# A change to a kernel

A Trainium2 kernel in raw Bass. Each change is traced through the code before it is run; then its result is given, and at the end why.

## The inputs

From the reference program:

~~~python
D_MODEL = 1024
BATCH = 1
SEQ = 512
DEPTH = 1
HEAD_DIM = 64
N_HEADS_A = 8
N_KV_A = 2
N_HEADS_B = 8
N_KV_B = 2
WIDTH_A = N_HEADS_A * HEAD_DIM
WIDTH_B = N_HEADS_B * HEAD_DIM
MIX_WIDTH = WIDTH_A + WIDTH_B
Q_BLOCK = 128
WINDOW = 128
GRID_W = 64
ROPE_THETA = 10000.0
EPS = 1e-6
D_FF = ((8 * D_MODEL + 3 * 256 - 1) // (3 * 256)) * 256
IN_COLS = (N_HEADS_A + 2 * N_KV_A + N_HEADS_B + 2 * N_KV_B) * HEAD_DIM
SPLITS = tuple(int(s) for s in np.cumsum([WIDTH_A, N_KV_A * HEAD_DIM, N_KV_A * HEAD_DIM,
                                           WIDTH_B, N_KV_B * HEAD_DIM])[:])
CHUNK = 64
MIX_WIDTH_2 = D_MODEL
ATTN_WIDTH = MIX_WIDTH_2 // 2
N_HEADS = 8
HEAD_DIM_2 = ATTN_WIDTH // N_HEADS
POOL_WIDTH = MIX_WIDTH_2 - ATTN_WIDTH
POOL_WINDOWS = (2, 4, 8, 16)
N_POOL_GROUPS = len(POOL_WINDOWS)
POOL_GROUP = POOL_WIDTH // N_POOL_GROUPS
IN_WIDTH = 3 * ATTN_WIDTH + N_HEADS + POOL_WIDTH
D_FF_2 = -(-(8 * D_MODEL) // (3 * 256)) * 256
def setup_inputs(seed=0):
    out = dict(first_inputs(seed))
    for name, value in second_inputs(seed + 1).items():
        if name != "x":
            out[name + "_2"] = value
    return out
def setup_inputs(seed=0):
    import zlib
    import numpy as np
    out = dict(_drawn_inputs(seed))
    spreads = {}
    factors = {'sink_b': 8.0}
    for name, (base, spread) in spreads.items():
        noise = np.random.default_rng([zlib.crc32(name.encode()), seed]).standard_normal(out[name].shape)
        drawn = base * np.exp(spread * noise) if base else spread * noise
        out[name] = __import__('jax').numpy.asarray(drawn.astype(out[name].dtype))
    for name, factor in factors.items():
        out[name] = (out[name] * factor).astype(out[name].dtype)
    return out
~~~

## The kernel

This version passes the check below. Parts that the changes do not touch are left out, as marked.

~~~python
import concourse.bass as bass
from concourse import mybir
from contextlib import ExitStack
F32 = mybir.dt.float32
F32R = mybir.dt.float32r
ALU = mybir.AluOpType
ACT = mybir.ActivationFunctionType
AX = mybir.AxisListType
D, S, NT, KD = 1024, 512, 4, 8
HD = 64
FC = 22
EPS = 1e-6
NEG = -1e30
SBUF0 = 16512
O_XN, O_GR, O_ID, O_IDR, O_SM = 0, 16384, 24576, 25088, 25600
O_RAW, RAW_N, RAW_B = 27648, 3, 4160
O_SPL, SPL_N, SPL_B = O_RAW + RAW_N * RAW_B, 4, 8320
O_H = O_SPL + SPL_N * SPL_B
O_Z = O_H + 32768
Z_B = 212832 - O_Z
C_GMIX, C_GN, C_PS, C_SINK, C_BF, C_SEL, C_M, C_QG, C_KG, C_N = 0, 8, 16, 20, 28, 36, 44, 52, 116, 184
class Sem:
    def __init__(self, name, handle):
        self.name, self.handle, self.n = name, handle, 0
class Queue:
    def __init__(self):
        self.items, self.seen, self.sem = [], {}, None
    def wait(self, *after):
        for t in after:
            if t is None:
                continue
            if isinstance(t, list):
                self.wait(*t)
                continue
            sem, n = t
            if self.seen.get(sem.name, 0) < n:
                self.seen[sem.name] = n
                self.items.append((None, sem.handle, n))
    def __call__(self, fn, *after):
        self.wait(*after)
        self.sem.n += 1
        self.items.append((fn, self.sem.handle, 1))
        return (self.sem, self.sem.n)
    def quiet(self, fn, *after):
        self.wait(*after)
        self.items.append((fn, None, 0))
    def dma(self, out, in_, sem, *after):
        self.wait(*after)
        sem.n += 16
        self.items.append((lambda e: e.dma_start(out, in_), sem.handle, 16))
        return (sem, sem.n)
    def last(self):
        return (self.sem, self.sem.n) if self.sem.n else None
    def run(self, eng):
        for fn, sem, n in self.items:
            if fn is None:
                eng.wait_ge(sem, n)
            elif sem is None:
                fn(eng)
            else:
                fn(eng).then_inc(sem, n)
class Slots:
    def __init__(self, slots):
        self.free = [(s, []) for s in slots]
    def take(self):
        return self.free.pop(0)
    def give(self, slot, *tokens):
        self.free.append((slot, list(tokens)))
def build_kernel(nc, a, out, stop=None, dump=None):
    ctx = ExitStack()
    def at(name, shape, dtype, off):
        return nc.alloc_sbuf_tensor_at(name, shape, dtype, offset=SBUF0 + off)
    def sem(name):
        return Sem(name, ctx.enter_context(nc.semaphore(name)))
    with ctx:
        sp, pe, dve, act, pool = Queue(), Queue(), Queue(), Queue(), Queue()
        queues = dict(pe=pe, dve=dve, act=act, pool=pool)
        def phase(name):
            for k, q in queues.items():
                q.sem = sem(f"{k}_{name}")
        marks = {}
        def now():
            return [q.last() for q in queues.values()]
        XN = at("XN", [128, NT, D], F32, O_XN)
        GR = at("GR", [128, 2, D], F32, O_GR)
        IDF = at("IDF", [128, 128], F32, O_ID)
        IDR = at("IDR", [128, 128], F32R, O_IDR)
        SMC = at("SMC", [128, C_N], F32, O_SM)
        WRK = at("WRK", [128, 512 - C_N], F32, O_SM + 4 * C_N)
        RAW = at("RAW", [128, RAW_N, RAW_B // 4], F32, O_RAW)
        SPL = at("SPL", [128, SPL_N, 2, SPL_B // 8], F32R, O_SPL)
        HT = at("HT", [128, KD, 2, S], F32R, O_H)
        def z(name, shape, dtype, off):
            n = 4
            for s in shape[1:]:
                n *= s
            assert off % 32 == 0 and off + n <= Z_B, (name, off, n, Z_B)
            return at(name, shape, dtype, O_Z + off)
        PS = ctx.enter_context(nc.psum_tensor("PS", [128, 8 * 512], F32))
        def bank(b, n=512, o=0):
            return PS[:, b * 512 + o:b * 512 + o + n]
        banks = Slots(range(8))
        wcol = [0]
        def work(n):
            c = wcol[0]
            wcol[0] += n
            assert wcol[0] <= 512 - C_N, wcol
            return WRK[:, c:c + n]
        def f(x):
            return x.bitcast(F32)
        def mm(out_, lhsT, rhs, start, stop):
            return lambda e: e.matmul(out_, lhsT, rhs, start=start, stop=stop, skip_group_check=True)
        def mm3(out_, l, r, start, stop, after=(), signal=False):
            (lh, ll), (rh, rl) = l, r
            pe.quiet(mm(out_, lh, rh, start, False), *after)
            pe.quiet(mm(out_, lh, rl, False, False))
            last = mm(out_, ll, rh, False, stop)
            return pe(last) if signal else pe.quiet(last)
        def a_copy(o, i, *after, scale=None):
            if scale is None:
                return act(lambda e: e.activation(o, i, ACT.Copy), *after)
            return act(lambda e: e.activation(o, i, ACT.Copy, scale=scale), *after)
        def a_fn(o, i, func, *after, **kw):
            return act(lambda e: e.activation(o, i, func, **kw), *after)
        def tt(q, o, x, y, op, *after):
            return q(lambda e: e.tensor_tensor(o, x, y, op), *after)
        def ts(q, o, x, s1, s2, op0, op1, *after):
            if s2 is None:
                return q(lambda e: e.tensor_scalar(o, x, s1, None, op0), *after)
            return q(lambda e: e.tensor_scalar(o, x, s1, s2, op0, op1), *after)
        def stt(o, x, s, y, op0, op1, *after):
            return dve(lambda e: e.scalar_tensor_tensor(o, x, s, y, op0, op1), *after)
        def copy(q, o, i, *after):
            return q(lambda e: e.tensor_copy(o, i), *after)
        def zero(q, o, *after):
            return q(lambda e: e.memset(o.bitcast(F32), 0.0), *after)
        o_sem = [sem(f"out{i}") for i in range(2 * NT)]
        def finish(loc=None):
            if loc is not None:
                for n, (name, ap) in enumerate(dump.items()):
                    sp.dma(out[name], ap(loc), o_sem[n], now())
            for s in o_sem:
                sp.wait((s, s.n))
            with nc.Block() as block:
                block.sync(sp.run)
                block.tensor(pe.run)
                block.vector(dve.run)
                block.scalar(act.run)
                block.gpsimd(pool.run)
        class Slot:
            def __init__(self, hi, lo, free=None):
                self.hi, self.lo, self.free, self.busy = hi, lo, free, False
        ring = [Slot(SPL[:, n, 0, :], SPL[:, n, 1, :]) for n in range(SPL_N)]
        units, turn_of = [], [0]
        def plan(src, n, slots=None):
            first = len(units)
            for i in range(src.shape[0]):
                if slots is None:
                    slot = ring[turn_of[0] % SPL_N]
                    turn_of[0] += 1
                else:
                    slot = slots[i]
                units.append((src[i], n, slot))
            return first
# ... lines 165 to 167 left out
        def w_load():
            i = wstate["load"]
            if i >= len(units):
                return
            wstate["load"] += 1
            src, n, _ = units[i]
            r = i % RAW_N
            loaded[i] = sp.dma(RAW[:, r, 0:n], src, raw_sem[r], raw_free[r])
# ... lines 176 to 191 left out
        def w_pieces(n_parts=4):
            u = {}
            def hi_():
                i = wstate["split"]
                assert i < len(units) and not units[i][2].busy and not wstate.get("open")
                wstate["split"], wstate["open"] = i + 1, True
                _, n, slot = units[i]
                slot.busy = True
                raw = RAW[:, i % RAW_N, 0:n]
                u.update(i=i, n=n, slot=slot, raw=raw, t=[a_copy(slot.hi[:, 0:n], raw, loaded[i], slot.free)])
            def lo_(p):
                w = u["n"] // n_parts
                c, slot = slice(p * w, (p + 1) * w), u["slot"]
                u["t"].append(tt(pool, slot.lo[:, c], u["raw"][:, c], f(slot.hi[:, c]), ALU.subtract,
                                 loaded[u["i"]], u["t"][0], slot.free))
                if p == n_parts - 1:
                    raw_free[u["i"] % RAW_N] = ready[u["i"]] = u["t"]
                    wstate["open"] = False
                    w_load()
            return [hi_] + [lambda p=p: lo_(p) for p in range(n_parts)]
        def w_get(i):
            while wstate["split"] <= i:
                assert w_split(), (i, wstate)
            return (units[i][2].hi, units[i][2].lo), ready[i]
        def w_done(i, tok, pump=True):
            units[i][2].busy, units[i][2].free = False, tok
            if pump:
                w_split()
        Z_QB, Z_KA, Z_KB, Z_VA, Z_VB, Z_QA = 0, 16384, 24576, 32768, 43008, 53248
        Z_PT, Z_P, Z_MSK, Z_SQ = 69632, 94208, 102400, 103936
        Z_XD, Z_ED = 8192, 40960
        XO = [z(f"XO{n}", [128, 2, 1024], F32R, o) for n, o in enumerate((Z_QA, Z_QA + 8192, Z_KA, Z_VA))]
        XD = [z(f"XD{n}", [128, 2, 1024], F32R, Z_XD + 8192 * n) for n in range(4)]
# ... lines 225 to 227 left out
        U_IN = plan(a["w1a"], 512)
        plan(a["w1"], 1024)
        U_OUT = plan(a["wo1"][0:4], 1024)
        plan(a["wo1"][4:8], 1024, xo)
        U_GU = plan(a["wgu1"], 1024)
        def plan_down(w):
            first = plan(w[0:14], 1024)
            plan(w[14:18], 1024, xd)
            plan(w[18:22], 1024)
            return first
        U_DN = plan_down(a["wd1"])
        U_FU = plan(a["wfu"], 1040)
        U_V = plan(a["wv"], 1024)
        U_QK = plan(a["wqk"], 1024)
        U_BAND = plan(a["band"], 1024)
        U_WP = plan(a["wpool"], 512)
# ... lines 244 to 246 left out
        def cut(pair, o, n):
            return pair[0][:, o:o + n], pair[1][:, o:o + n]
        def ht(k, o, n):
            return HT[:, k, 0, o:o + n], HT[:, k, 1, o:o + n]
        phase("p1")
        XT = z("XT", [128, KD, S], F32, Z_PT)
# ... lines 253 to 257 left out
        def load_xt(n, ks):
            t = sp.dma(XT[:, ks, :], a["xT"][:, ks, :], xt_sem[n])
            for k in range(ks.start, ks.stop):
                t_xt[k] = t
# ... lines 262 to 269 left out
        QA = z("QA", [128, 8, S], F32R, Z_QA)
        QB = z("QB", [128, 8, S], F32R, Z_QB)
        QBf = z("QBf", [128, 8, S], F32, Z_QB)
        KA = z("KA", [128, 2, 2, S], F32R, Z_KA)
        KB = z("KB", [128, 2, 2, S], F32R, Z_KB)
        VA = z("VA", [128, NT, 2, 320], F32R, Z_VA)
        VB = z("VB", [128, NT, 2, 320], F32R, Z_VB)
        MSK = z("MSK", [128, 384], F32, Z_MSK)
        SQ = z("SQ", [128, S], F32, Z_SQ)
        TABA = z("TABA", [128, 2, NT, HD], F32, 86016)
        TG = z("TG", [128, 4, NT, HD], F32, 88064)
        TMP = [z("TMP0", [128, 3, S], F32, 92160), z("TMP1", [128, 3, S], F32, Z_PT),
               z("TMP2", [128, 3, S], F32, Z_PT + 6144)]
        ST = [z("ST0", [128, 8, 128], F32R, 98304), z("ST1", [128, 8, 128], F32R, Z_PT + 12288)]
        STB = at("STB", [128, 8, 128], F32R, O_H + 6 * 4096)
        TABB = at("TABB", [128, 2, NT, HD], F32, O_GR + 4096)
        TB2 = at("TB2", [128, S], F32, O_GR + 6144)
        JUNK = GR[:, 0, :]
        MH = work(8)
        ONE = work(2)
        t_mh = pool(lambda e: e.memset(MH, -0.5))
        t_one = pool(lambda e: e.memset(ONE, 1.0))
        t_zv = [zero(pool, VA[:, :, :, :]), zero(pool, VB[:, :, :, :])]
        def rsqrt(o, x, n, *after):
            return tt(pool, o, x, MH[:, 0:n], ALU.pow, t_mh, *after)
# ... lines 295 to 327 left out
        def project(u0, sizes, n, outs, b_free, toks):
            def chunk(u, k, o, end):
# ... lines 330 to 339 left out
                else:
                    for i in range(NT):
                        t = mm3(outs[i], ht(k, i * 128, 128), w, False, last, after=[t_ht[k], t_w],
                                signal=last or (i == NT - 1 and end))
                        if last:
                            toks[i] = t
# ... lines 346 to 354 left out
        for _, after in tmp.free[1:] + stage.free[1:]:
# ... lines 356 to 387 left out
        def tile(i):
            return slice(i * 128, (i + 1) * 128)
        t_va, t_ka, t_vb, t_kb, t_qa, t_qb = ([None] * NT for _ in range(6))
        b1 = [banks.take() for _ in range(NT)]
        t_c1 = [None] * NT
        for k, part in enumerate(project(U_IN, (1, 1, 2, 2, 2), 512, [bank(b) for b, _ in b1],
                                         [fr for _, fr in b1], t_c1)):
            part()
            if k in (0, 1, 3, 5):
                w_split()
        kv_part = {}
        def kv_norm():
# ... lines 400 to 402 left out
            T, KR = TMP[s], TMP[s2][:, 0:2, :].rearrange("p a (i n) -> p (a i) n", n=256)
# ... lines 404 to 417 left out
            def rope(x, t_x, tab, t_tab_, dst, cs):
                t1 = tt(pool, v2(per[1]), v2(x), cs[0].unsqueeze(2).to_broadcast([128, NT, 2, HD]), ALU.mult, t_x,
                        t_tab_)
                t2 = [tt(dve, v2(per[2])[:, :, :, o:o + 32], v2(x)[:, :, :, 32 - o:64 - o],
                         cs[1][:, :, o:o + 32].unsqueeze(2).to_broadcast([128, NT, 2, 32]), ALU.mult, t_x, t_tab_)
                      for o in (0, 32)]
                return tt(dve, dst, per[1], per[2], ALU.add, t1, t2)
# ... lines 425 to 430 left out
        def kv(i, t_read):
            b = b1[i][0]
            rxi = rx[:, i:i + 1]
            tv = []
            for V, o, zt in ((VA, 128, t_zv[0]), (VB, 384, t_zv[1])):
                dst = V[:, i, 0, 64:320].rearrange("p (h c) -> p h c", c=128)[:, :, 0:HD]
                tv.append(a_copy(dst, heads(bank(b, 128, o)), t_read, zt, t_rx, scale=rxi))
            for V, o, th, out_ in ((VA, 128, tv[0], t_va), (VB, 384, tv[1], t_vb)):
                dst = lambda hl: V[:, i, hl, 64:320].rearrange("p (h c) -> p h c", c=128)[:, :, 0:HD]
                tl = stt(dst(1), heads(bank(b, 128, o)), rxi, f(dst(0)), ALU.mult, ALU.subtract, tv)
                out_[i] = [th, tl]
            banks.give(b, tl)
        def kv_round(i):
            st, t_S = stage.take()
            twice = heads(kv_part["KR"][:, i, :]).unsqueeze(2).to_broadcast([128, 4, 2, HD])
            dst = lambda hl: ST[st][:, :, :].rearrange("p (h s) (c d) -> p h s c d", s=2, d=HD)[:, :, hl, :, :]
            th = a_copy(dst(0), twice, kv_part["r"], t_S)
            tl = tt(dve, dst(1), twice, f(dst(0)), ALU.subtract, th, t_S)
            if i == NT - 1:
                tmp.give(kv_part["s2"], th, tl)
            kv_part[i] = (st, [th, tl])
        def kv_turn(i):
            st, t_s = kv_part[i]
            t, (t_ka[i], t_kb[i]) = turn_halves(ST[st], t_s, [KA[:, :, :, tile(i)].rearrange("p h s t -> p (h s) t"),
                                                              KB[:, :, :, tile(i)].rearrange("p h s t -> p (h s) t")],
                                                (act, act))
            stage.give(st, t)
# ... lines 458 to 484 left out
        def round_heads(R, dst, t_r, t_S):
            th = a_copy(dst[:, :, 0:HD], R, t_r, t_S)
            return [th, tt(dve, dst[:, :, HD:128], R, f(dst[:, :, 0:HD]), ALU.subtract, th, t_S)]
        def q_a_norm(i):
            s, t_T = tmp.take()
            ss, r = work(8), work(8)
            t = a_fn(TMP[s][:, 1, :], bank(b2[i][0]), ACT.Square, t_c2[i], t_T)
            t = dve(lambda e: e.tensor_reduce(ss, heads(TMP[s][:, 1, :]), AX.X, ALU.add), t)
            t = ts(dve, ss, ss, ex64[:, i:i + 1], None, ALU.add, None, t, t_ex64)
            qa_part[i] = (s, r, rsqrt(r, ss, 8, t))
        def q_a_rope(i):
            s, r, t_r8 = qa_part[i]
            QN, T1, T2 = (TMP[s][:, n, :] for n in range(3))
            t_qn = tt(dve, heads(QN), heads(bank(b2[i][0])), r.unsqueeze(2).to_broadcast([128, 8, HD]), ALU.mult, t_r8)
            banks.give(b2[i][0], t_qn)
            cg = TG[:, 0, i, :].unsqueeze(1).to_broadcast([128, 8, HD])
            sg = TG[:, 1, i, :].rearrange("p (t d) -> p t d", t=2).unsqueeze(1).to_broadcast([128, 8, 2, 32])
            t1 = tt(pool, heads(T1), heads(QN), cg, ALU.mult, t_qn, t_tg)
            t2 = tt(dve, halves(T2), halves(QN)[:, :, ::-1, :], sg, ALU.mult, t_qn, t_tg)
            qa_part[i] = (s, [t1, t2])
        def q_a_round(i):
            s, t12 = qa_part[i]
            st, t_S = stage.take()
            t_r = tt(dve, TMP[s][:, 0, :], TMP[s][:, 1, :], TMP[s][:, 2, :], ALU.add, t12)
            t = round_heads(heads(TMP[s][:, 0, :]), ST[st], t_r, t_S)
            tmp.give(s, t)
            qa_part[i] = (st, t)
        def q_a_turn(i):
            st, t_s = qa_part[i]
            t, t_qa[i] = turn_halves(ST[st], t_s, [QA[:, 0:4, tile(i)], QA[:, 4:8, tile(i)]], (act, dve))
            stage.give(st, t)
        def q_b_raw():
            for i in range(NT):
                t_qb[i] = a_copy(QBf[:, 0:4, tile(i)], bank(b3[i][0]).rearrange("p (c d) -> p c d", d=128),
                                 t_c3[i], t_rx8, scale=rx8[:, i:i + 1])
                banks.give(b3[i][0], t_qb[i])
        q_a_norm(0)
        q_a_norm(1)
# ... lines 523 to 548 left out
        LAG = 3
        def zero_blocks(places, keys, *after):
            out_ = []
            for h in (0, 1):
                ks = [set(keys(2 * h)), set(keys(2 * h + 1))]
                js = sorted(ks[0] | ks[1])
                for q in (0, 1):
                    for j in js:
                        if j not in ks[q]:
                            out_ += [zero(pool, x[:, :, j - js[0], q * 128:(q + 1) * 128], *after) for x in places[h]]
            return out_
        def attend(unit, P, fill):
            n_units = len(unit)
            st = [dict() for _ in unit]
            ot = {}
            def span(kind, h):
                ks = [j for i in (2 * h, 2 * h + 1) for j in kind["keys"](i)]
                return min(ks), max(ks) + 1
            def step_scores(u):
                kind, p, h, e, i = unit[u]
                mask, sink = kind.get("mask"), kind.get("sink")
                d = st[u]
                n = 128 * len(kind["keys"](i))
                b, free = banks.take()
                t_s = kind["scores"](p, e, i, bank(b, n), free)
                (cols, cfree), (ps, pfree) = ring5.take(), p_slots.take()
                nm, den, rd = (cols[:, c:c + 1] for c in range(3))
                pt = P[:, ps, 0:n]
                if sink is not None:
                    t_sk = copy(pool, P[:, ps, n:n + 1], sink(2 * p + e), pfree, t_nsink)
                if mask is None:
                    t_m = dve(lambda e_: e_.tensor_reduce(nm, bank(b, n), AX.X, ALU.max, negate=True), t_s, cfree)
                    src = bank(b, n)
                else:
                    m, t_mask = mask(i)
                    init = 3e38 if sink is None else nsink[:, 2 * p + e:2 * p + e + 1]
                    t_m = dve(lambda e_: e_.tensor_tensor_reduce(pt, bank(b, n), m, -1.0, init, ALU.add, ALU.min, nm),
                              t_s, cfree, pfree, t_mask, t_nsink)
                    banks.give(b, t_m)
                    src = pt
                if sink is not None:
                    src, t_m = P[:, ps, 0:n + 1], [t_m, t_sk]
                d.update(cols=cols, ps=ps, pt=pt, n=n, src=src, t_m=t_m, nm=nm, den=den, rd=rd, pfree=pfree, b=b)
            def step_exp(u):
                kind, p, h, e, i = unit[u]
                d = st[u]
                nm, den, src = d["nm"], d["den"], d["src"]
                if kind.get("mask") is None:
                    d["e"] = a_fn(d["pt"], src, ACT.Exp, d["t_m"], d["pfree"], bias=nm, accum_out=den)
                    banks.give(d["b"], d["e"])
                else:
                    d["e"] = a_fn(src, src, ACT.Exp, d["t_m"], bias=nm, scale=-1.0, accum_out=den)
            def step_norm(u):
                d = st[u]
                pt, den, rd = d["pt"], d["den"], d["rd"]
                t_r = dve(lambda e_: e_.reciprocal(rd, den), d["e"])
                d["p"] = pool(lambda e_: e_.tensor_scalar(pt, pt, rd, 1.0, ALU.mult, ALU.mult), t_r, d["e"])
                ring5.give(d["cols"], d["p"])
            def step_turn(u):
                kind, p, h, e, i = unit[u]
                d = st[u]
                ks = kind["keys"](i)
                j0, j1 = span(kind, h)
                if i % 2 == 0:
                    d["pt_slot"] = kind["pt"][h].take()
                else:
                    d["pt_slot"] = st[u - 1]["pt_slot"]
                PT, free = d["pt_slot"]
                b, bfree = banks.take()
                for c in range(len(ks)):
                    fn = (lambda c: lambda e_: e_.transpose(bank(b, 128, c * 128), d["pt"][:, c * 128:(c + 1) * 128],
                                                            IDF[:, :]))(c)
                    if c == len(ks) - 1:
                        t = pe(fn, d["p"], bfree, t_idf)
                    else:
                        pe.quiet(fn, d["p"], bfree, t_idf)
                p_slots.give(d["ps"], t)
                q = (i % 2) * 128
                dst = lambda hl: PT[:, hl, ks[0] - j0:ks[-1] + 1 - j0, q:q + 128]
                blocks = bank(b, d["n"]).rearrange("p (c d) -> p c d", d=128)
                th = a_copy(dst(0), blocks, t, free)
                tl = tt(dve, dst(1), blocks, f(dst(0)), ALU.subtract, th, free)
                banks.give(b, tl)
                d["t"] = [th, tl]
            def step_pv(u, part):
                kind, p, h, e, i = unit[u]
                j0, j1 = span(kind, h)
                PT = st[u]["pt_slot"][0]
                js = list(range(j0, j1))
                cut_ = (len(js) + 1) // 2
                mine = js[:cut_] if part == 0 else js[cut_:]
                if h == 0 and e == 0 and part == 0:
                    ot[0] = banks.take()
                ob, free = ot[0]
                for j in mine:
                    first = h == 0 and e == 0 and j == j0
                    last = j == j1 - 1
                    t = mm3(bank(ob, 256, h * 256), kind["values"](p, e, j),
                            (PT[:, 0, j - j0, :], PT[:, 1, j - j0, :]), first, last and h == 1 and e == 1,
                            after=[free, st[u]["t"], st[u - 1]["t"], kind["t_v"]], signal=last)
                if part == 1:
                    kind["pt"][h].give(PT, t, st[u]["pt_slot"][1])
                    if h == 1 and e == 1:
                        banks.give(ob, *kind["done"](p, bank(ob), t))
            for n in range(n_units + LAG + 3):
                if n < n_units:
                    step_scores(n)
                if 0 <= n - 1 < n_units:
                    step_norm(n - 1)
                for fn in fill.get(n, ()):
                    fn()
                if 0 <= n - LAG < n_units:
                    step_turn(n - LAG)
                if n < n_units:
                    step_exp(n)
                for lag, part in ((LAG + 1, 0), (LAG + 2, 1)):
                    u = n - lag
                    if 0 <= u < n_units and unit[u][4] % 2 == 1:
                        step_pv(u, part)
        def pairs(kind):
            return [(kind, p, h, e, i) for p in range(4) for h in (0, 1) for e in (0, 1) for i in (2 * h, 2 * h + 1)]
        def mt(k):
            return HT[:, k, 0, :], HT[:, k, 1, :]
        t_mt = [None] * 8
        SQSA = at("SQSA", [128, S], F32, O_GR)
        SQSB = z("SQSB", [128, S], F32, Z_VA + 8192)
        def group_norm_chunk(k0, sqs, sq_state, t_free):
            def done(p, ob, t):
                k = k0 + p
                g = SMC[:, C_GN + k:C_GN + k + 1]
                hi, lo = mt(k)
                th = a_copy(hi, ob, t, t_free, scale=g)
                t_sq = a_fn(sqs if p == 0 else SQ[:, :], ob, ACT.Square, t, sq_state["free"], sq_state.get("sq"))
                tl = stt(lo, ob, g, f(hi), ALU.mult, ALU.subtract, th, t_sq, t_free)
                if p == 0:
                    sq_state["t"] = t_sq
                else:
                    sq_state["t"] = sq_state["sq"] = tt(pool, sqs, sqs, SQ[:, :], ALU.add, t_sq, sq_state["t"])
                t_mt[k] = [th, tl]
                return t_sq, tl
            return done
        def group_rstd(r, sqs, sq_state):
            b, free = banks.take()
            for i in range(NT):
                t = pe(mm(bank(b, 1, i), sqs[:, tile(i)], ONE[:, 0:1], i == 0, i == NT - 1), sq_state["t"], free, t_one)
            t = ts(dve, r, bank(b, 4), 1.0 / 512, EPS, ALU.mult, ALU.add, t)
            banks.give(b, t)
            return rsqrt(r, r, 4, t)
        def qk_scores(Q, K, keys, t_q, t_k):
            def scores(p, e, i, o, free):
                ks = keys(i)
                kk = slice(ks[0] * 128, ks[-1] * 128 + 128)
                q = Q[:, 2 * p + e, tile(i)]
                pe.quiet(mm(o, q, K[:, p // 2, 0, kk], True, False), free, t_q[i], [t_k[j] for j in ks])
                return pe(mm(o, q, K[:, p // 2, 1, kk], False, True))
            return scores
        t_tb2, rope_t = [None], {}
        def rope_piece(i, n):
            v = lambda x: x.rearrange("p c (h d) -> p c h d", d=HD)
            tb = TB2[:, :].rearrange("p (c d) -> p c d", c=4)
            if n < 4:
                c = slice(2 * (n % 2), 2 * (n % 2) + 2)
                src, dst = QBf[:, c, tile(i)], QBf[:, 4 + c.start:4 + c.stop, tile(i)]
            if n < 2:
                co = TABB[:, 0, i, :].unsqueeze(1).unsqueeze(1).to_broadcast([128, 2, 2, HD])
                rope_t[i, n] = tt(pool, v(dst), v(src), co, ALU.mult, t_qb[i], t_tabb)
            elif n < 4:
                c2 = slice(0, 4)
                x, y = ((0, 32), (32, 0))[n - 2]
                si = TABB[:, 1, i, x:x + 32].unsqueeze(1).unsqueeze(1).to_broadcast([128, 4, 2, 32])
                rope_t[i, n] = tt(pool, v(tb)[:, :, :, x:x + 32], v(QBf[:, c2, tile(i)])[:, :, :, y:y + 32], si,
                                  ALU.mult, t_qb[i], t_tb2[0], t_tabb)
            else:
                c = slice(2 * (n - 4), 2 * (n - 4) + 2)
                dst = QBf[:, 4 + c.start:4 + c.stop, tile(i)]
                rope_t[i, n] = tt(pool, dst, dst, tb[:, c, :], ALU.add, [rope_t[i, m] for m in range(4)])
                if n == 5:
                    t_tb2[0] = [rope_t[i, 4], rope_t[i, 5]]
        stb = [None]
        def q_b_round(i):
            R = QBf[:, 4:8, tile(i)].rearrange("p c (h d) -> p c h d", d=HD)
            dst = lambda o: STB[:, :, o:o + HD].rearrange("p (c h) d -> p c h d", h=2)
            th = a_copy(dst(0), R, t_tb2[0], stb[0], t_ht_free)
            stb[0] = [th, tt(dve, dst(HD), R, f(dst(0)), ALU.subtract, th)]
        def q_b_turn(i):
            t, t_qb[i] = turn_halves(STB, stb[0], [QB[:, 0:4, tile(i)], QB[:, 4:8, tile(i)]], (act, act))
            stb[0] = [stb[0], t]
        PTA = [z(f"PTA{n}", [128, 2, NT, 256], F32R, Z_PT + 8192 * n) for n in range(3)]
        PTB = [z(f"PTB{n}", [128, 2, 3, 256], F32R, Z_PT + 6144 * n) for n in range(4)]
        P = z("P", [128, 4, S], F32, Z_P)
        q_a_turn(3)
        pt_a = Slots(PTA)
        for sl in pt_a.free + p_slots.free:
            sl[1].append(now())
        t_msk = sp.dma(MSK[:, :], a["mask"][:, 0:384], c_sem[4])
        t_ht_free = []
        sqa, sqb = dict(free=[]), dict(free=[])
        def start_b():
            parts3[7]()
            w_split()
            q_b_raw()
            t_ht_free.append(pe.last())
            sqa["free"].append(now())
        va = lambda V: (lambda p, e, j: tuple(V[:, j, hl, 64 + 128 * (p // 2) - 64 * e:192 + 128 * (p // 2) - 64 * e]
                                              for hl in (0, 1)))
        keys_a = lambda i: range(NT)
        keys_b = lambda i: range(max(0, i - 1), min(NT - 1, i + 1) + 1)
        pt_b = [Slots(PTB[2:4]), Slots(PTB[0:2])]
        def zeros(kind_pt, keys, h):
            places = [[], []]
            places[h] = [x for x, _ in kind_pt[h].free]
            t = [now(), zero_blocks(places, keys, now())]
            for _, after in kind_pt[h].free:
                after.append(t)
        kind_a = dict(pt=[pt_a, pt_a], keys=keys_a, scores=qk_scores(QA, KA, keys_a, t_qa, t_ka), values=va(VA), t_v=t_va,
                      done=group_norm_chunk(0, SQSA[:, :], sqa, t_ht_free))
        kind_b = dict(pt=pt_b, keys=keys_b, scores=qk_scores(QB, KB, keys_b, t_qb, t_kb), values=va(VB), t_v=t_vb,
                      mask=lambda i: (MSK[:, 128:384] if i == 0 else MSK[:, 0:256] if i == 3 else MSK[:, 0:384], t_msk),
                      sink=lambda h: nsink[:, h:h + 1],
                      done=group_norm_chunk(4, SQSB[:, :], sqb, t_ht_free))
        ra, rb = work(4), work(4)
        t_r = {}
        def stats_a():
            t_r["a"] = group_rstd(ra, SQSA[:, :], sqa)
            for n in range(2):
                t_gr[n] = sp.dma(GR[:, n, :], a["gain"][n].to_broadcast([128, D]), g_sem[n], now())
            sqb["free"].append(pe.last())
            sqb["sq"] = sqa["sq"]
            for slot in xo:
                slot.busy, slot.free = False, pe.last()
        bo = [[None, None] for _ in range(NT)]
        t_o = {}
        def out_part(i, part, ks):
            bo[i][part] = [banks.take() for _ in range(2)]
            for c in range(2):
                for n, (u, k) in enumerate(ks):
                    t_o[i, part, c] = out_unit(i, part, c, u, k, n == 0, n == len(ks) - 1, n == len(ks) - 1)
        def out_unit(i, part, c, u, k, first, last, signal):
            pair, t_w = w_get(u)
            m = mt(k)
            b, free = bo[i][part][c]
            return mm3(bank(b), (m[0][:, tile(i)], m[1][:, tile(i)]), cut(pair, c * 512, 512), first, last,
                       after=[free if first else None, t_w, t_mt[k]], signal=signal)
        def out_3(part, ks):
            i = NT - 1
            if bo[i][part] is None:
                bo[i][part] = [banks.take() for _ in range(2)]
            for u, k in ks:
                for c in range(2):
                    t = t_o[i, part, c] = out_unit(i, part, c, u, k, k % 4 == 0, k % 4 == 3, True)
                w_done(u, t, pump=False)
        half_a = [(U_OUT + k, k) for k in range(4)]
        half_b = [(U_OUT + k, k) for k in range(4, 8)]
        t_gr = [None, None]
        fill = {}
        def put(n, fn):
            fill.setdefault(n, []).append(fn)
        put(0, parts3[6])
        put(1, start_b)
        for i in range(NT):
            for n in range(6):
                put(2 + 7 * i + n, lambda i=i, n=n: rope_piece(i, n))
            put(9 + 7 * i, lambda i=i: q_b_round(i))
            put(11 + 7 * i, lambda i=i: q_b_turn(i))
        put(32 + LAG + 3, stats_a)
        at_step = 34 + LAG + 3
        for n in range(4):
            for fn in w_pieces():
                put(at_step, fn)
                at_step += 1
        put(64 + LAG + 1, lambda: out_part(0, 0, half_a))
        put(32 + LAG, lambda: zeros(pt_b, keys_b, 0))
        put(32 + LAG + 2, lambda: zeros(pt_b, keys_b, 1))
        attend(pairs(kind_a) + pairs(kind_b), P, fill)
        t_attn = now()
        if stop == "attnB":
            return finish(locals())
        HALF = (slice(0, 512), slice(512, 1024))
        ecols = Slots([work(3) for _ in range(6)])
        def row_rstd(srcs, junk, *after):
            cols, cf = ecols.take()
            sq = [a_fn(junk[:, HALF[c]], src, ACT.Square, t, cf, *after, scale=1.0 / 32, accum_out=cols[:, c:c + 1])
                  for c, (src, t) in enumerate(srcs)]
            t = ts(dve, cols[:, 0:1], cols[:, 0:1], cols[:, 1:2], EPS, ALU.add, ALU.add, *sq)
            return cols, sq, rsqrt(cols[:, 2:3], cols[:, 0:1], 1, t)
        def add_normed(i, srcs, gain, t_gain, E, gap, *after):
            cols, sq, t_r_ = row_rstd(srcs, E[:, 1, :], *after)
            gap()
            read, t_xi = [], []
            for c, (src, t) in enumerate(srcs):
                read.append(stt(E[:, 0, HALF[c]], src, cols[:, 2:3], gain[:, HALF[c]], ALU.mult, ALU.mult,
                                t_r_, sq, t, t_gain, *after))
                t_xi.append(tt(pool if c and i < NT - 1 else dve, XN[:, i, HALF[c]], XN[:, i, HALF[c]], E[:, 0, HALF[c]], ALU.add,
                               read[-1]))
            ecols.give(cols, read)
            return read, t_xi
        def normed(i, t_xi, gain, t_gain, E, gap, *after):
            cols, sq, t_r_ = row_rstd([(XN[:, i, HALF[c]], t_xi[c]) for c in range(2)], E[:, 1, :], *after)
            gap()
            t = [stt(E[:, 1, h], XN[:, i, h], cols[:, 2:3], gain[:, h], ALU.mult, ALU.mult, t_r_, sq, t_gain, *after)
                 for h in HALF]
            ecols.give(cols, t)
            return t
        t_h = [None] * NT
        hbuf = {}
        def turn_h(E, slots):
            def turn_(i):
                s, t_n = hbuf.pop(i)
                toks = []
                for half in range(2):
                    t, t2 = turn(lambda c, half=half: E[:, s, 1, half * 512 + c * 128:half * 512 + (c + 1) * 128],
                                 t_n[half], 4, lambda hl: HT[:, 4 * half:4 * half + 4, hl, tile(i)])
                    toks.append(t2)
                slots.give(s, t)
                t_h[i] = toks
            return turn_
        def no_gap():
            pass
        def both(gaps):
            def run():
                gaps[0]()
                gaps[1]()
            return run
# ... lines 872 to 879 left out
            def gap():
                turn_(1)
                w_split()
# ... lines 883 to 889 left out
        def ffn(u0, G, SG, GP, t_low, t_high, turn_):
            sg, gp = Slots([0, 1]), Slots([0, 1])
            t_g = []
            def products(u, b, free, c0, n, first, last, done, mid=None):
                pair, t_w = w_get(u)
                for k in range(KD):
                    if k == 5 and mid:
                        mid()
                    t = mm3(bank(b, n, c0), cut(pair, k * 128, 128), ht(k, c0, n), first and k == 0, last and k == 7,
                            after=[free, t_w, t_h[c0 // 128:(c0 + n) // 128]], signal=k == 7)
                if done:
                    w_done(u, t)
                return t
# ... lines 903 to 928 left out
        def down(u0, G, t_g):
            bs = [[banks.take() for _ in range(2)] for _ in range(NT)]
            toks = {}
            def products(i, c, u, k, first, last, signal):
                pair, t_w = w_get(u)
                b, free = bs[i][c]
                return mm3(bank(b), (G[:, k, 0, tile(i)], G[:, k, 1, tile(i)]), cut(pair, c * 512, 512), first, last,
                           after=[free if first else None, t_w, t_g[k]], signal=signal)
            for slot in xd:
                slot.busy = True
            for k in range(14):
                for i in range(NT):
                    for c in range(2):
                        t = products(i, c, u0 + k, k, k == 0, False, i == NT - 1 and c == 1)
                if k == 7:
                    for slot in xd:
# ... lines 945 to 948 left out
            def m(i):
                for c in range(2):
                    for k in range(14, FC):
                        toks[i, c] = products(i, c, u0 + k, k, False, k == FC - 1, k == FC - 1)
            def m3(ks):
                for k in ks:
                    for c in range(2):
                        t = toks[3, c] = products(3, c, u0 + k, k, False, k == 17, True)
                    w_done(u0 + k, t, pump=False)
            return bs, toks, m, [lambda ks=ks: m3(ks) for ks in ((18, 19), (20, 21), (14, 15), (16, 17))]
        phase("o1")
        E = z("E", [128, 2, 2, D], F32, Z_PT)
# ... lines 961 to 976 left out
        def m_o1(i):
            if i > 0:
                out_part(i, 0, half_a)
            out_part(i, 1, half_b)
            if i == 0:
                t_r["b"] = group_rstd(rb, SQSB[:, :], sqb)
# ... lines 983 to 989 left out
        G = z("G", [128, FC, 2, S], F32R, 8192)
        SG = z("SG", [128, 2, S], F32, 0)
        GP = z("GP", [128, 2, S], F32, 4096)
# ... lines 993 to 1001 left out
        E = z("E2", [128, 2, 2, D], F32, Z_ED)
        e_slots = Slots([0, 1])
        def chain_d1(i, gaps):
            s, free = e_slots.take()
            srcs = [(bank(bs[i][c][0]), t_dn[i, c]) for c in range(2)]
            read, t_xi = add_normed(i, srcs, GR[:, 0, :], t_gr[0], E[:, s, :, :], gaps[0], free, t_dead)
            for c in range(2):
                banks.give(bs[i][c][0], read[c])
            hbuf[i] = (s, normed(i, t_xi, GR[:, 1, :], t_gr[1], E[:, s, :, :], gaps[1]))
# ... lines 1011 to 1023 left out
        YH = z("YH", [128, 2, S], F32R, Z_YH)
        MSK2 = z("MSK2", [128, S], F32, Z_MK2)
        U = z("U", [128, 2, NT, S], F32R, Z_R + 16384)
        Z_L = Z_R + 32768
        LT = z("LT", [128, 4, 32], F32, Z_L)
        ZF = z("ZF", [128, 6, 32], F32, Z_L + 512)
        TRI = z("TRI", [128, S], F32, Z_L + 1280)
        CR = z("CR", [128, S], F32, Z_L + 3328)
        bfu = {}
        def fu(i, mid=None):
            (b0, f0), (b1_, f1) = banks.take(), banks.take()
            for k in range(KD):
                if k == 4 and mid:
                    mid()
                u = U_FU + k // 2
# ... lines 1039 to 1042 left out
                t = mm3(bank(b1_, 256), ht(k, i * 128, 128), cut(pair, o + 264, 256), first, last, after=[f1],
                        signal=last or (i == NT - 1 and k % 2 == 1))
                if i == NT - 1 and k % 2 == 1:
                    w_done(u, t)
            tz = tt(dve, ZF[:, 0, 8 * i:8 * i + 8], bank(b0, 8), SMC[:, C_BF:C_BF + 8], ALU.add, t, t_down, t_smc)
# ... lines 1048 to 1061 left out
        t_down = now()
        t_c = [sp.dma(TRI[:, :], a["tri"], c_sem[1], t_down), sp.dma(MSK2[:, :], a["mask2"], c_sem[4], t_down)]
        t_x0 = [zero(pool, x, t_down) for x in (X2[:, :], YH[:, :, :], V2[:, :, :, :, 64:128])]
        zf, nz, mn, ex_, ln_, m0 = (ZF[:, n, :] for n in range(6))
# ... lines 1066 to 1077 left out
        bv = [banks.take() for _ in range(NT)]
        t_v = [None] * NT
        for k, part in enumerate(project(U_V, (2, 2, 2, 2), 512, [bank(b) for b, _ in bv],
                                         [fr for _, fr in bv], t_v)):
            part()
            if k % 2:
                w_split()
        t_v2 = []
        for i in range(NT):
            o = [V2[:, i, hl, :, :].rearrange("p c (s d) -> p c s d", d=HD)[:, :, ::2, :] for hl in (0, 1)]
            src = bank(bv[i][0]).rearrange("p (c s d) -> p c s d", s=2, d=HD)
            th = a_copy(o[0], src, t_v[i], t_down)
            tl = tt(dve, o[1], src, f(o[0]), ALU.subtract, th)
            banks.give(bv[i][0], tl)
            t_v2.append([th, tl])
        TL = z("TL", [128, 2, S], F32, 0)
        CH = z("CH", [128, S], F32R, Z_L + 3328)
        for j in range(NT):
            n = S - 128 * j
            t = pe(mm(PS[rows, cb * 512 + 128 * j:cb * 512 + S], LT[:, j, :], TRI[:, 0:n], j == 0, j == NT - 1),
                   t_lf, t_c[0], cfree)
        crow = PS[rows, cb * 512:cb * 512 + S]
        hi, lo, w2 = CH[rows, :], TL[rows, 0, :], TL[rows, 1, :]
# ... lines 1101 to 1125 left out
        P = z("P2", [128, 4, S], F32, Z_R)
        PTC = [[z(f"PTC{n}", [128, 2, 2, 256], F32R, Z_R + 8192 + 4096 * n) for n in range(2)],
               [z(f"PTC{n}", [128, 2, NT, 256], F32R, Z_R + 8192 * n) for n in (2, 3)]]
        pt_c = [Slots(x) for x in PTC]
        for sl in p_slots.free:
            sl[1].append(now())
# ... lines 1132 to 1164 left out
        def out_pool(g):
            i, c = g // 2, g % 2
            b, free = banks.take()
            for k in range(4):
                pair, t_w = w_get(U_OUT2 + k)
                m = mt(4 + k)
                t = mm3(bank(b), (m[0][:, tile(i)], m[1][:, tile(i)]), cut(pair, c * 512, 512), k == 0, k == 3,
                        after=[free, t_w, t_mt[4 + k]], signal=k == 3 or g == 7)
                if g == 7:
                    w_done(U_OUT2 + k, t, pump=False)
            t_xp[i][c] = tt(dve, XN[:, i, HALF[c]], XN[:, i, HALF[c]], bank(b), ALU.add, t)
            banks.give(b, t_xp[i][c])
        t_yh = [None, None]
        def pick(h, *after):
            o, y = YH[rows, h % 2, :], f(Y2[rows, :])
            t_yh[h % 2] = ts(pool, o, y, SMC[rows, C_SEL + h:C_SEL + h + 1], 1.0, ALU.mult, ALU.mult, t_xy, t_x0,
                             *after)
        keys_c = lambda i: range(i + 1)
        def scores_c(p, e, i, o, free):
            n = 128 * (i + 1)
            r = slice(64 * e, 64 * e + 64)
            mm3(o, (Q2[r, p, 0, tile(i)], Q2[r, p, 1, tile(i)]), (K2[r, p, 0, 0:n], K2[r, p, 1, 0:n]), True, False,
                after=[free, t_q2[p], t_k2[p]])
            t = pe(mm(o, X2[:, tile(i)], YH[:, e, 0:n], False, True), t_yh[e])
            if i == NT - 1 and p < 3:
                pick(2 * p + 2 + e, t)
            return t
        def pair_c(p, ob, t):
            hi, lo = mt(p)
            th = a_copy(hi, ob, t, t_pl)
            tl = tt(dve, lo, ob, f(hi), ALU.subtract, th, t_pl)
            t_mt[p] = [th, tl]
            return [tl]
        pick(0)
        pick(1)
        for n in range(2):
            t_gr[n] = sp.dma(GR[:, n, :], a["gain"][4 + n].to_broadcast([128, D]), g_sem[n], t_down)
        zeros(pt_c, keys_c, 0)
        kind_c = dict(pt=pt_c, keys=keys_c, scores=scores_c, mask=lambda i: (MSK2[:, S - 128 * (i + 1):], t_c[1]),
                      values=lambda p, e, j: tuple(V2[:, j, hl, p, 64 * e:64 * e + 128] for hl in (0, 1)),
                      t_v=[t_v2, t_x0], done=pair_c)
        fill = {}
        put(0, lambda: band(0))
        put(1, lambda: band(1))
        put(1, lambda: band(2))
        put(2, lambda: band(3))
        for g in range(4):
            put(3 + g, lambda g=g: pool_mix(g))
        for g in range(8):
            put(8 + 2 * g, lambda g=g: out_pool(g))
        for at_step in (4, 5, 6):
            put(at_step, w_split)
        at_step = 23
        for n in range(4):
            put(at_step, w_split)
            at_step += 3
        put(4, lambda: zeros(pt_c, keys_c, 1))
        attend(pairs(kind_c), P, fill)
        t_attn = now()
        if stop == "attn2":
            return finish(locals())
        phase("o2")
        E = z("E3", [128, 2, 2, D], F32, Z_R)
# ... lines 1228 to 1230 left out
        def m_o2(i, ks=range(4), by_unit=False):
            for c, k in ([(c, k) for k in ks for c in range(2)] if by_unit else [(c, k) for c in range(2) for k in ks]):
                u = U_OUT2 + 4 + k
                pair, t_w = w_get(u)
                m = mt(k)
                b, free = bs[i][c]
                t = t_o2[i, c] = mm3(bank(b), (m[0][:, tile(i)], m[1][:, tile(i)]), cut(pair, c * 512, 512), k == 0,
                                     k == 3, after=[free if k == 0 else None, t_w, t_mt[k]],
                                     signal=k == 3 or by_unit)
                if by_unit and c == 1:
                    w_done(u, t, pump=False)
        def add_plain(i, t, bs_i):
            outs = []
            for c, h in enumerate(HALF):
                outs.append(tt(dve, XN[:, i, h], XN[:, i, h], bank(bs_i[c][0]), ALU.add, t[i, c], t_xp[i][c]))
                banks.give(bs_i[c][0], outs[-1])
            return outs
        def chain_o2(i, gaps):
            s, free = e_slots.take()
            t_xi = add_plain(i, t_o2, bs[i])
            hbuf[i] = (s, normed(i, t_xi, GR[:, 0, :], t_gr[0], E[:, s, :, :], both(gaps), free, t_attn))
# ... lines 1252 to 1262 left out
        E = z("E4", [128, 2, 2, D], F32, Z_ED)
        e_slots = Slots([0, 1])
        def chain_d2(i, gaps):
            s, free = e_slots.take()
            t_xi = add_plain(i, t_dn, bs[i])
            t_n = normed(i, t_xi, GR[:, 1, :], t_gr[1], E[:, s, :, :], both(gaps), free, t_dead)
            e_slots.give(s, [sp.dma(out[0, tile(i), h], E[:, s, 1, h], o_sem[2 * i + c], t_n[c])
                             for c, h in enumerate(HALF)])
        tail(m_d, m_d3, chain_d2, lambda i: None)
        finish()
def pack(inputs):
# ... lines 1274 to 1276 left out
    def kmajor(w, per):
        k, n = w.shape
        return w.reshape(k // (128 * per), per, 128, n).transpose(0, 2, 1, 3).reshape(-1, 128, per * n)
    def colmajor(w):
        return w.reshape(8, 128, -1, 128).transpose(2, 1, 0, 3).reshape(-1, 128, 1024)
    def gate_up(g, u):
        return c(np.stack([colmajor(g), colmajor(u)], axis=1).reshape(-1, 128, 1024))
# ... lines 1284 to 1303 left out
    a["wd2"] = c(f("w_down_2")[0].reshape(22, 128, 1024))
    band = np.zeros((2, 128, 4, 256), np.float32)
    s, t = np.arange(128)[:, None], np.arange(256)[None, :]
    for g, width in enumerate((2, 4, 8, 16)):
# ... lines 1308 to 1311 left out
    a["band"] = band.reshape(2, 128, 1024)
    smc = np.zeros((128, C_N), np.float32)
    col = lambda v: v.reshape(-1, 128).T
    smc[:, C_GMIX:C_GMIX + 8] = col(f("norm_mix_pre")[0])
# ... lines 1316 to 1338 left out
    def table(ang):
        ang = ang.astype(np.float32).astype(np.float64)
        co, si = np.cos(ang), np.sin(ang)
        both = np.stack([np.concatenate([co, co], axis=1), np.concatenate([-si, si], axis=1)])
        return c(both.reshape(2, 4, 128, 64).transpose(2, 0, 1, 3).astype(np.float32))
# ... lines 1344 to 1346 left out
    before, after = np.where(j >= i, 0.0, NEG), np.where(j <= i, 0.0, NEG)
    a["mask"] = c(np.concatenate([before, np.zeros((128, 128)), after], axis=1).astype(np.float32))
    a["mask2"] = c(np.concatenate([np.zeros((128, 384)), after], axis=1).astype(np.float32))
    a["tri"] = c(np.concatenate([i <= j, np.ones((128, 384))], axis=1).astype(np.float32))
    return a
def kernel(**inputs):
    import concourse.bacc as _bacc
    from concourse import mybir as _mybir
    from concourse.bass_utils import run_bass_kernel_spmd as _run
    nc = _bacc.Bacc("TRN2", target_bir_lowering=False, num_devices=1)
    arrays = {f"in_{name}": v for name, v in pack(inputs).items()}
    aps = {name[3:]: nc.dram_tensor(name, v.shape, _mybir.dt.from_np(v.dtype), kind="ExternalInput").ap()
           for name, v in arrays.items()}
    out = nc.dram_tensor("out_0", (1, S, D), F32, kind="ExternalOutput").ap()
    build_kernel(nc, aps, out)
    r = _run(nc, [arrays], core_ids=[0])
    return r.results[0]["out_0"]
~~~

## The check

Each version is built for the chip and then run in the instruction-level simulator with its race detector on. The run must end, and the outputs must be finite and agree with the reference within bounds. A version can fail by a data race, a semaphore race, a deadlock, NaN or inf, wrong values, a read of memory that it has not written, or a refusal by the build. The simulator fills memory that was never written with NaN and refuses most reads of bytes that still belong to an earlier tile.

## Change 1, to the kernel above

~~~diff
--- before.py
+++ after.py
@@ -650,7 +650,7 @@
                     kind["pt"][h].give(PT, t, st[u]["pt_slot"][1])
                     if h == 1 and e == 1:
                         banks.give(ob, *kind["done"](p, bank(ob), t))
-            for n in range(n_units + LAG + 3):
+            for n in range(n_units + LAG + 4):
                 if n < n_units:
                     step_scores(n)
                 if 0 <= n - 1 < n_units:
@@ -661,7 +661,7 @@
                     step_turn(n - LAG)
                 if n < n_units:
                     step_exp(n)
-                for lag, part in ((LAG + 1, 0), (LAG + 2, 1)):
+                for lag, part in ((LAG + 2, 0), (LAG + 3, 1)):
                     u = n - lag
                     if 0 <= u < n_units and unit[u][4] % 2 == 1:
                         step_pv(u, part)
@@ -810,15 +810,15 @@
                 put(2 + 7 * i + n, lambda i=i, n=n: rope_piece(i, n))
             put(9 + 7 * i, lambda i=i: q_b_round(i))
             put(11 + 7 * i, lambda i=i: q_b_turn(i))
-        put(32 + LAG + 3, stats_a)
-        at_step = 34 + LAG + 3
+        put(32 + LAG + 4, stats_a)
+        at_step = 34 + LAG + 4
         for n in range(4):
             for fn in w_pieces():
                 put(at_step, fn)
                 at_step += 1
         put(64 + LAG + 1, lambda: out_part(0, 0, half_a))
-        put(32 + LAG, lambda: zeros(pt_b, keys_b, 0))
-        put(32 + LAG + 2, lambda: zeros(pt_b, keys_b, 1))
+        put(32 + LAG + 1, lambda: zeros(pt_b, keys_b, 0))
+        put(32 + LAG + 3, lambda: zeros(pt_b, keys_b, 1))
         attend(pairs(kind_a) + pairs(kind_b), P, fill)
         t_attn = now()
         if stop == "attnB":
~~~

### Trace

1. The hunks in order.
 - `range(n_units + LAG + 4)`: one more trip of `attend`, for both calls.
 - `((LAG + 2, 0), (LAG + 3, 1))`: `step_pv` runs one trip later. It touches the PT slots, bank `ot[0]` and the PE queue.
 - `stats_a` moves from fill step 38 to 39, and the `w_pieces` run starts at 41 instead of 40.
 - `zeros(pt_b, keys_b, 0)` moves from 35 to 36, and `zeros(pt_b, keys_b, 1)` from 37 to 38. They touch PTB2/PTB3 and PTB0/PTB1.

2. Trip count. With 64 units, n runs 0..70. Unit 63 gets part 0 at 68 and part 1 at 69. Trip 70 is idle, just as the old range had an idle last trip 69. All PV work is reached.

3. Does a later give empty a slot list? Pair k (units 2k, 2k+1) takes its PT at step 2k+3, and gives it at part 1 of unit 2k+1, step 2k+7. `step_turn` precedes `step_pv` in a trip, so at 2k+7 pairs k, k+1 and k+2 are all live. `PTA` has `range(3)`, which is exactly enough, and pair k uses PTA[k % 3]. For kinds b and c each h has two slots. For h = 0 the takes are at 8m+3 and 8m+5, the gives at 8m+7 and 8m+9, and the next take is at 8m+11. No list runs dry.

4. Output bank. Part 0 of the first pair of the next p runs at 8m+6; `banks.give(ob, ...)` for the previous p runs at 8m+5. Only one `ob` is live, as `ot[0]` needs.

5. `stats_a` at 39. Kind a's last done is unit 31, part 1, at step 37, so `sqa["t"]` is final. The first B done is unit 39 at 45, so `sqb["free"]` and `sqb["sq"]` are set in time. The weight pieces occupy 41..60, inside the loop, and `out_part` at 68 follows them. This closes.

6. `zeros(pt_b, keys_b, 1)` at 38: the first h = 1 pair of kind b is units 36 and 37, and its take is at `n - LAG` = 36, so step 39. The zeroing comes first, and both PTB0 and PTB1 are still in the free list. Pair 15, in PTA[0], finished PV at 37, which `now()` covers.

7. `zeros(pt_b, keys_b, 0)` at 36: is it still ahead of its first take? The first B unit is 32, with i = 0 and h = 0. `step_turn(n - LAG)` reaches it at n = 35, where `kind["pt"][h].take()` pops PTB2. The fill at 36 then runs `places[h] = [x for x, _ in kind_pt[h].free]`, which now holds only PTB3. At the old step 35 the fill ran before `step_turn`, and both slots were listed. So PTB2 is never zeroed, and never receives the `now()` tokens.

8. Which bytes matter? For h = 0, `keys_b(0)` is {0, 1} and `keys_b(1)` is {0, 1, 2}. The block to zero is therefore j = 2, q = 0, columns 0:128, hi and lo. Unit 32 writes only blocks 0..1 at q = 0; unit 33 writes blocks 0..2 at q = 128:256. Nothing writes `PTB2[:, :, 2, 0:128]`. At step 38 and 39, `step_pv(33, ...)` runs j = 0, 1 and then j = 2; the last reads `PT[:, 0, 2, :]` and `PT[:, 1, 2, :]` over all 256 columns.

9. What do they hold? Relative to Z_PT, PTB2 starts at 12288. The hi block is at 14336..14848, which is PTA1's lo block j = 2. The lo block is at 17408..17920, which is PTA2's hi block j = 1, holding pair 14's probabilities. These are finite leftovers of another tensor, read under PTB2 with no write under it.

10. Does the missing `now()` race first? PTB2 spans 12288..18432. Of the last A pairs, pair 14 sits in PTA2 (from 16384); the overlap is its hi blocks 0 and 1, read by part 0 at step 34. Part 1 at step 35 reads hi from 18432 up and lo beyond. The ACT copy into PTB2 waits for unit 32's transposes, queued on PE after step 34, and the Trainium skill states that matmuls finish in program order. Pair 13's PV ended at 33. No race appears on these bytes.

11. Weighing. The certain fault is the unwritten PTB2 block, first read at step 39, on every schedule. It should be met as a read of bytes that still hold PTA's data. If that were let through, B-head outputs for the first 128 queries would gain spurious probabilities times V block 2, for e = 0 of every p, and the values would be wrong. The stale-data read comes first.

Verdict before the run: it reads memory that it has not written, or goes out of bounds (chance of passing: 3 in 100).

### Result

The version read memory that it had not written, or went out of bounds.

~~~text
RuntimeError: Attempt to read data for sbuf tensor PTB2_93 (id: 50) accessed memory that's potentially conflicting with
  - PTA1_89 (line 72, 
~~~

## Trying a fix

Steps 7 to 9 found it: PTB2_93 (id: 50) is read over PTA1_89 bytes (its line 72; text then cut), since `zeros` at 36 misses PTB2. PTB2 needs zeroing at 35, but PTB3 only at 36: its lo block, 23552..24064, is pair 14's `PTA2`, read until 35.

~~~diff
--- before.py
+++ after.py
@@ -755,9 +755,10 @@
         keys_b = lambda i: range(max(0, i - 1), min(NT - 1, i + 1) + 1)
         pt_b = [Slots(PTB[2:4]), Slots(PTB[0:2])]
-        def zeros(kind_pt, keys, h):
+        def zeros(kind_pt, keys, h, count=None):
             places = [[], []]
-            places[h] = [x for x, _ in kind_pt[h].free]
+            picked = kind_pt[h].free[:count]
+            places[h] = [x for x, _ in picked]
             t = [now(), zero_blocks(places, keys, now())]
-            for _, after in kind_pt[h].free:
+            for _, after in picked:
                 after.append(t)
         kind_a = dict(pt=[pt_a, pt_a], keys=keys_a, scores=qk_scores(QA, KA, keys_a, t_qa, t_ka), values=va(VA), t_v=t_va,
@@ -818,4 +819,5 @@
                 at_step += 1
         put(64 + LAG + 1, lambda: out_part(0, 0, half_a))
+        put(32 + LAG, lambda: zeros(pt_b, keys_b, 0, 1))
         put(32 + LAG + 1, lambda: zeros(pt_b, keys_b, 0))
         put(32 + LAG + 3, lambda: zeros(pt_b, keys_b, 1))
~~~

At 35 only PTB2 is zeroed, before its take; its bytes end at 18432, where pair 14's remaining reads begin. At 36 only PTB3 is free, `now()` covers those reads, and its take comes at 37. The risk is that PTB2 is written while other bytes of PTA2 are still read. `QB` and `QBf` already share memory tile by tile in the passing kernel, so this should be accepted. The later PV and slot counts stay. Chance of passing: 90 in 100.

The patched version passed the check.

The run confirms that the split cures the fault: PTB2 is cleared before its take. It was not run on a chip. Later PV, `stats_a` and weight pieces stay; only PTB2's clearing returns to 35. For PTB3, 36 is the first step that serves but not the only one: a fill at 37 also precedes its take. The run did not test the PTB3 delay alone, so its need rests on the code. The h = 1 clearing at 38 precedes its take at 39 and needs no mending.

## Why change 1 failed

The rule comes from code and message: for most reads, a block that is read must first be written or cleared under its own name, and the PV matmuls' read of PTB2 is one of them. Before the change, the fill at 35 ran ahead of `step_turn`, and pair 14's PV had ended at 34, so one call, with its `now()` tokens taken at that step, served both h = 0 slots. A chip would be harmed by the code: leftover probabilities would enter the B sums (not run).

The trace in hindsight. Steps 7 and 8 decided it, and they hold. Step 9's addresses recount correctly. The result settles that the stale read is met, and that no race stopped the run before it. The patched version passed with PTB2 cleared while pair 14's part 1 was still to come. Step 11's wrong-values consequence stays not run. The deciding steps 7 and 8 rest on printed lines.

To carry over. When a software-pipelined loop's stages and the fills tied to them are shifted, check each fill that walks a free list against the step of the first take, which may not have moved with the rest, and against the last read of the bytes that it clears, which may have.
